# A change to a kernel

A Trainium2 kernel in raw Bass. Each change is traced through the code before it is run; then its result is given, and at the end why.

## The inputs

From the reference program:

~~~python
D_MODEL = 1024
BATCH = 1
SEQ = 256
DEPTH = 1
MEM_LEN = 256
DA_HEADS = 8
DA_HEAD_DIM = 64
DA_QK = DA_HEADS * 2 * DA_HEAD_DIM
DA_V = DA_HEADS * 2 * DA_HEAD_DIM
Q_BLOCK = 128
SSD_EXPAND = 2
SSD_INNER = SSD_EXPAND * D_MODEL
SSD_HEAD_DIM = 64
SSD_HEADS = SSD_INNER // SSD_HEAD_DIM
SSD_GROUPS = 4
SSD_HEADS_PER_GROUP = SSD_HEADS // SSD_GROUPS
SSD_STATE = 128
SSD_CONV = 4
SSD_CHUNK = 128
SSD_CONV_DIM = SSD_INNER + 2 * SSD_GROUPS * SSD_STATE
XA_HEADS = 4
XA_HEAD_DIM = D_MODEL // XA_HEADS
D_FF = 2816
N_BRANCH = 2
IN_SIZES = (DA_QK, DA_QK, DA_V, SSD_INNER, SSD_CONV_DIM, SSD_HEADS, N_BRANCH * D_MODEL)
IN_WIDTH = DA_QK + DA_QK + DA_V + SSD_INNER + SSD_CONV_DIM + SSD_HEADS + N_BRANCH * D_MODEL
NORM_EPS = 1e-6
SUBLN_EPS = 1e-5
HY_WIDTH = 512
HY_ORDER = 2
SHORT_CONV = 3
FILTER_EMB = 33
FILTER_HIDDEN = 64
DECAY_TARGET = 1e-2
FAST_DECAY = 0.3
SLOW_DECAY = 1.5
MIN_DECAY = math.log(DECAY_TARGET) / SLOW_DECAY
MLA_HEADS = 8
QK_NOPE = 64
V_DIM = 64
def setup_inputs(seed=0):
    out = dict(first_inputs(seed))
    for name, value in second_inputs(seed + 1).items():
        if name != "x":
            out[name + "_2"] = value
    return out
def setup_inputs(seed=0):
    import zlib
    import numpy as np
    out = dict(_drawn_inputs(seed))
    spreads = {}
    factors = {'ffn1_pre_g': 3.074,
     'ffn1_post_g': 4.753,
     'mix_post_g': 4.131,
     'b_gate': 8.0,
     'da_lambda_q1': 8.0,
     'da_subln_g': 6.563,
     'ssd_conv_b': 4.035,
     'ssd_norm_g': 5.479,
     'xa_pre_g': 4.973,
     'xa_post_g': 4.904,
     'mem_norm_g': 3.29,
     'ffn2_pre_g': 7.162,
     'ffn2_post_g': 8.0,
     'g_norm_2': 8.0,
     'b_gate_2': 21.402,
     'b_short_2': 8.0,
     'b_f1_2': 8.0,
     'freq_1_2': 8.0,
     'b_f2_2': 8.0,
     'freq_2_2': 8.0,
     'hy_bias_2': 5.097,
     'g_cq_2': 64.0,
     'w_uq_2': 3.772,
     'g_ckv_2': 64.0,
     'g_qn_2': 64.0,
     'g_kn_2': 64.0}
    for name, (base, spread) in spreads.items():
        noise = np.random.default_rng([zlib.crc32(name.encode()), seed]).standard_normal(out[name].shape)
        drawn = base * np.exp(spread * noise) if base else spread * noise
        out[name] = __import__('jax').numpy.asarray(drawn.astype(out[name].dtype))
    for name, factor in factors.items():
        out[name] = (out[name] * factor).astype(out[name].dtype)
    return out
~~~

## The kernel

This version passes the check below. Parts that the changes do not touch are left out, as marked.

~~~python
import math
from contextlib import ExitStack
import numpy as np
import concourse.bass as bass
from concourse import mybir
F32 = mybir.dt.float32
F32R = mybir.dt.float32r
I32 = mybir.dt.int32
ALU = mybir.AluOpType
ACT = mybir.ActivationFunctionType
AX = mybir.AxisListType
P = 128
SEQ = 256
TOK = SEQ // P
# ... lines 15 to 21 left out
DA_DIM = 64
SSD_INNER = 2048
SSD_HEADS = 32
SSD_GROUPS = 4
SSD_CONV = 4
# ... lines 27 to 34 left out
MLA_HEADS = 8
# ... lines 36 to 54 left out
    def add(stage, w, cols, kt=KD, row=0):
# ... lines 56 to 125 left out
FIRST_PARTS, SECOND_PARTS = 2, 2
# ... lines 127 to 142 left out
MIXED = [slice(0, 2), slice(2, 4), slice(4, 6), slice(6, 7), slice(7, 8)]
Y_TURNS = [4, 5, 6, 7, 0, 1, 2, 3]
POST = ["ffn1_post_g", "mix_post_g", "xa_post_g", "ffn2_post_g"]
def shape_constants():
    i = np.arange(P)
    upper = (i[:, None] <= i[None, :]).astype(np.float32)
    strict = (i[:, None] > i[None, :]).astype(np.float32)
    causal = np.where(strict.T > 0, np.float32(-1e30), np.float32(0))
    mask = np.concatenate([causal, np.zeros((P, P), np.float32), causal], axis=1)
    square = np.concatenate([np.eye(P, dtype=np.float32), upper, strict, mask], axis=1)
    w = 2 * np.pi * (np.arange(SEQ) + 0.5) / (2 * SEQ)
    s = np.arange(SEQ)
    def tiles(m):
        return np.ascontiguousarray(m.reshape(-1, P, m.shape[1]).transpose(1, 0, 2).astype(np.float32))
# ... lines 157 to 162 left out
    fold = ahead.copy()
# ... lines 164 to 178 left out
def program(nc, a, out):
    with ExitStack() as ctx:
        def sb(name, shape, dt=F32, scope=ctx):
            return scope.enter_context(nc.sbuf_tensor("sb_" + name, shape, dt))
        sems = {}
        def S(name):
# ... lines 185 to 191 stand in the diff
        xa_r = sb("xa_r", [P, TOK])
        fcols = sb("fcols", [FILTER_HIDDEN, 4])
        sub_g = sb("sub_g", [P, 1])
        ssq = sb("ssq", [P, TOK])
        post_ssq = sb("post_ssq", [P, TOK, 4])
        post_sum = sb("post_sum", [P, TOK])
        ssd_ssq = sb("ssd_ssq", [P, TOK, SSD_GROUPS])
        w_raw = [sb(f"w_raw{i}", [P, BLOCK]) for i in range(RING)]
        w_hi = [sb(f"w_hi{i}", [P, BLOCK], F32R) for i in range(STAGES)]
        w_lo = [sb(f"w_lo{i}", [P, BLOCK], F32R) for i in range(STAGES)]
        x = sb("x", [P, TOK, D])
        newton = sb("newton", [P, 3, 16])
        hT_hi = sb("hT_hi", [P, KD, SEQ], F32R)
        hT_lo = sb("hT_lo", [P, KD, SEQ], F32R)
        square = sb("square", [P, 6 * P])
        ident, upper, strict, causal = square[:, 0:P], square[:, P:2 * P], square[:, 2 * P:3 * P], square[:, 3 * P:]
        cols = sb("cols", [P, NCOLS])
        rows = sb("rows", [P, NROWS])
        c_ssq = sb("c_ssq", [P, 2, TOK])
        post_eps = sb("post_eps", [P, TOK])
# ... lines 212 to 218 left out
        def place(at, name, shape, dt=F32):
            with ExitStack() as here:
                places[0] += 1
                if at:
                    sb(f"before{places[0]}", [P, int(at * 256)], F32, here)
                return sb(name, shape, dt, here)
# ... lines 225 to 255 left out
        ssd_bF = place(48, "ssd_bF", [P, SSD_GROUPS, SEQ])
        ssd_cF = place(52, "ssd_cF", [P, SSD_GROUPS, SEQ])
        ssd_bT = place(56, "ssd_bT", [P, SSD_GROUPS, P])
        ssd_dtt = place(58, "ssd_dtt", [P, 6, TOK * SSD_HEADS])
        ssd_dt = place(59.5, "ssd_dt", [P, TOK, SSD_HEADS])
        ssd_A = place(59.75, "ssd_A", [P, TOK, SSD_HEADS])
        ssd_conv = place(60, "ssd_conv", [P, 2, 2, SEQ])
        ssd_xF = place(64, "ssd_xF", [P, 2, 2, SEQ])
        ssd_xdd = place(60, "ssd_xdd", [P, SSD_INNER])
# ... lines 265 to 274 stand in the diff
        ssd_t = place(97, "ssd_t", [P, 512])
        ssd_eA = place(99, "ssd_eA", [P, SSD_HEADS])
        ssd_decay = place(99.25, "ssd_decay", [P, SSD_HEADS])
        ssd_ecs = place(99.5, "ssd_ecs", [P, SSD_HEADS])
        da_v = place(60, "da_v", [P, TOK, D])
# ... lines 280 to 367 left out
        def full(eng, key, turn=0):
            bank, _, n, b = fills[key]
            if b is None:
                eng.wait_ge(bank_full[bank], n)
            else:
                eng.wait_ge(block_done, b + 1 + TURN * turn)
            return banks[bank]
        def read(ins, key):
            ins.then_inc(bank_read[fills[key][0]], 1)
        def wait_read(eng, key, turn=0):
            eng.wait_ge(bank_read[fills[key][0]], fills[key][1] + turn)
        block = ctx.enter_context(nc.Block())
        @block.tensor
        def _(pe):
            def claim(key, bank, b=None):
                if used[bank]:
                    pe.wait_ge(bank_read[bank], used[bank])
                used[bank] += 1
                if b is None:
                    filled[bank] += 1
                fills[key] = (bank, used[bank], filled[bank], b)
                return banks[bank]
# ... lines 390 to 395 left out
            def ends(ins, key):
                ins.then_inc(bank_full[fills[key][0]], 1)
# ... lines 398 to 472 left out
            def turn(o, src):
                return pe.transpose(o, src, ident)
# ... lines 475 to 525 left out
            def first_block():
# ... lines 527 to 529 left out
                for k in range(KD):
                    pe.wait_ge(S("x_odd" if k % 2 else "x_even"), k // 2 + 1)
                    if k % (KD // FIRST_PARTS) == 0:
                        part = k // (KD // FIRST_PARTS)
                        pe.wait_ge(w_landed[0] if part == FIRST_PARTS - 1 else S(f"part_landed0.{part}"), 16)
# ... lines 535 to 545 left out
            def ffn_part(n, norm):
# ... lines 547 to 559 left out
                def down_block(c, turn=0, parts=(512,), all_three=False):
# ... lines 561 to 563 left out
                    for k in range(2):
                        pe.wait_ge(S("ffn_lo"), FF_TILES * (n - 1) + 2 * c + 1 + k + 2 * turn)
                        for i in range(4):
# ... lines 567 to 577 left out
                            if c == PAIRS - 1 and k == 1 and i < 3:
                                ends(mm, f"down{n}.{i}")
# ... lines 580 to 602 left out
            hi, lo = weights(FIRST["dt"], KD, SSD_HEADS)
            o, ready = claim("dt", FIRST["dt"] % 3, FIRST["dt"]), norm_done(2)
            for k in range(KD):
                ready(k)
                mm = product(o[0:SSD_HEADS, 0:SEQ], hi[:, k, :], lo[:, k, :], hT_hi[:, k, :], hT_lo[:, k, :],
                             k == 0, k == KD - 1)
            mm.then_inc(block_done, 1)
            def dt_turn():
                wait_read(pe, "dt")
                o = claim("dtT", 5)
                for t in range(TOK):
                    mm = pe.transpose(o[:, t * SSD_HEADS:(t + 1) * SSD_HEADS], ssd_dtF[:, t * P:(t + 1) * P],
                                      ident[0:SSD_HEADS, 0:SSD_HEADS])
                ends(mm, "dtT")
            xbc, qkv, zb, gb = FIRST["xbc"], FIRST["qkv"], FIRST["z"], FIRST["gate"]
            def xbc_turn(i):
                pe.wait_ge(S("xbc_silu"), i + 1)
                o = claim(f"xT{i}", 3 + i % 2)
                for c in range(2):
                    if i < 8:
                        for t in range(TOK):
                            mm = turn(o[:, t * 256 + c * P:t * 256 + (c + 1) * P], ssd_xF[:, i % 2, c, t * P:(t + 1) * P])
# ... lines 625 to 652 stand in the diff
                    ends(pe.matmul(o[:], ssd_bT[:, g, :], ssd_xdd[:, g * 512:(g + 1) * 512], start=True, stop=True),
                         f"state{g}")
            def ssd_diag(u):
                c, g = divmod(u, SSD_GROUPS)
                pe.wait_ge(S("ssd_xdt"), 2 * c + g // 2 + 1)
                pe.wait_ge(S("ssd_M"), 2 * u + 2)
                o = claim(f"diag{u}", 7)
                for r in range(8):
                    for half in range(2):
                        rows = slice(half * 64, (half + 1) * 64)
                        at = r % 4 * P + half * 64
                        mm = pe.matmul(o[rows, r * 64:(r + 1) * 64], ssd_M[:, r // 4, at:at + 64],
                                       ssd_xdt[:, (8 * g + r) * 64:(8 * g + r + 1) * 64], start=True, stop=True)
                ends(mm, f"diag{u}")
                if c:
                    wait_read(pe, f"state{g}")
                    o = claim(f"yoff{g}", 6)
                    ends(pe.matmul(o[:], ssd_cF[:, g, P:2 * P], ssd_state[:, g, :], start=True, stop=True), f"yoff{g}")
            for i in range(12):
                if i < 8:
                    feature_block(f"qkv{i}", qkv + i, 2, hT_hi, hT_lo)
# ... lines 674 to 680 stand in the diff
                    ssd_unit(i - 1)
                if 2 <= i <= 9:
                    ssd_diag(i - 2)
            def da_scores(h):
                for j in range(2):
                    o = claim(f"das{h}.{j}", 3 + j)
                    r = slice(j * DA_DIM, (j + 1) * DA_DIM)
                    pe.matmul(o[:, 0:P], da_q[r, h, 0:P], da_k[r, h, 0:P], start=True, stop=True)
                    mm = pe.matmul(o[:, P:P + SEQ], da_q[r, h, P:SEQ], da_k[r, h, :], start=True, stop=True)
                    ends(mm, f"das{h}.{j}")
            def da_turn(h):
# ... lines 692 to 695 left out
                ends(mm, f"daT{h}")
            def da_out(h):
                wait_read(pe, f"daT{h}")
                o = claim(f"dao{h}", 6)
                e = slice(h * P, (h + 1) * P)
                pe.matmul(o[:, 0:P], da_PT[:, 0:P], da_v[:, 0, e], start=True, stop=True)
                pe.matmul(o[:, P:2 * P], da_PT[:, P:2 * P], da_v[:, 0, e], start=True, stop=False)
                ends(pe.matmul(o[:, P:2 * P], da_PT[:, 2 * P:3 * P], da_v[:, 1, e], start=False, stop=True), f"dao{h}")
            def y_turn(kp):
# ... lines 705 to 709 left out
                ends(mm, f"yT{kp}")
# ... lines 711 to 1046 left out
        def _(act):
            rounded = [SPLIT_FROM]
            def round_block(b, turn=0):
# ... lines 1050 to 1052 left out
                act.activation(w_hi[b % STAGES][:], w_raw[b % RING][:], ACT.Copy).then_inc(w_hi_in, 1)
            def round_second(part):
# ... lines 1055 to 1057 left out
                act.wait_ge(w_landed[1] if last else S(f"part_landed1.{part}"), 16)
                act.activation(w_hi[1][:, c], w_raw[1][:, c], ACT.Copy).then_inc(w_hi_in if last else S("part_hi"), 1)
# ... lines 1060 to 1066 left out
            def copy(key, dst, src):
                read(act.activation(dst, src, ACT.Copy), key)
# ... lines 1069 to 1082 left out
            def ffn_part(n):
# ... lines 1084 to 1087 left out
                def high(j, turn=0):
# ... lines 1089 to 1091 left out
                    act.activation(f["hi"][:, j % 2, :], f["act"][:, j % 2, :], ACT.Copy).then_inc(S("ffn_hi"), 1)
# ... lines 1093 to 1130 left out
                def mem_high(side):
                    act.wait_ge(S("mem_n"), 4 * side + 4)
                    k = slice(4 * side, 4 * side + 4)
                    act.activation(mem_hi[:, k, :], mem_T[:, k, :], ACT.Copy).then_inc(S("mem_hi"), 1)
# ... lines 1135 to 1174 left out
            for k in range(0, KD, 2):
                act.wait_ge(S(f"xT_in{k // (KD // FIRST_PARTS)}"), 16)
                act.activation(hT[:, k, :], hT[:, k, :], ACT.Copy, scale=first_g[:, k:k + 1]).then_inc(S("x_even"), 1)
            for side in range(2):
                act.wait_ge(S("x_even"), 2 * side + 2)
                act.wait_ge(S("x_odd"), 2 * side + 2)
                k = slice(4 * side, 4 * side + 4)
                act.activation(hT_hi[:, k, :], hT[:, k, :], ACT.Copy).then_inc(S("x_hi"), 1)
            for part in range(SECOND_PARTS):
                round_second(part)
# ... lines 1185 to 1194 left out
            for i in range(4):
# ... lines 1196 to 1198 left out
                o = full(act, f"kv{i}")
                copy(f"kv{i}", xa_k[:, 2 * i:2 * i + 2, :], two(o))
                after(FIRST["xa_k"] + i)
                if i == 2:
                    norm_high(2, "mix_pre_g", hT_hi)
# ... lines 1204 to 1222 stand in the diff
                    act.wait_ge(S("xbc_silu"), i - 1)
                for c in range(2):
                    ch = 2 * i + c
                    act.activation(ssd_conv[:, i % 2, c, :], o[:, c * SEQ:(c + 1) * SEQ], ACT.Identity,
                                   scale=col("ssd_conv_w", SSD_CONV * ch + SSD_CONV - 1),
                                   bias=col("ssd_conv_b", ch)).then_inc(S("conv_tap"), 1)
            for i in range(12):
                last_tap(i)
                after(FIRST["xbc"] + i)
# ... lines 1232 to 1238 stand in the diff
                    if i <= 8:
                        copy(f"xT{i - 1}", ssd_y[:, :, (i - 1) * 256:i * 256], two(o))
# ... lines 1241 to 1246 stand in the diff
                if i < 8:
                    copy(f"qkv{i}", (da_q if i < 4 else da_k)[:, 2 * h:2 * h + 2, :], two(o))
                else:
# ... lines 1250 to 1265 stand in the diff
            post_gain(1, POST[1])
            act.wait_ge(S("lam_dot"), 2)
            act.activation(da_lam[:, 2:4], da_lam[:, 0:2], ACT.Exp).then_inc(S("lam_exp"), 1)
            def da_exps(h):
                act.wait_ge(S("da_max"), h + 1)
                if h:
                    act.wait_ge(S("da_P"), 2 * h)
                for j in range(2):
                    for q in range(2):
                        c = slice(0, P) if q == 0 else slice(P, P + SEQ)
                        ins = act.activation(da_p[:, j, c], da_s[:, j, c], ACT.Exp, bias=da_st[:, 1, 2 * j + q:2 * j + q + 1],
                                             scale=DA_DIM ** -0.5, accum_out=da_st[:, 2, 2 * j + q:2 * j + q + 1])
                        ins.then_inc(S("da_exp"), 1)
            def da_rows(h):
# ... lines 1280 to 1285 left out
                copy(f"dao{h}", da_o[:, h, :, :], o[:, 0:SEQ].rearrange("p (t c) -> p t c", t=TOK))
            def da_columns(h):
                o = full(act, f"daT{h}")
                copy(f"daT{h}", da_PT[:], o[:, 0:384])
            def y_columns(k):
                return (hT_hi, hT_lo) if k < 8 else (y2_hi, y2_lo)
            def y_high(kp):
                o = full(act, f"yT{kp}")
                for i in range(2):
                    k = 2 * kp + i
                    ins = act.activation(y_columns(k)[0][:, k % 8, :], o[:, i * SEQ:(i + 1) * SEQ], ACT.Copy,
                                         scale=col("ssd_norm_g", k))
                ins.then_inc(S("y_hi"), 1)
            def gate_bias(i):
                o = full(act, f"gate{i}")
                for c in range(2):
                    ins = act.activation(mix_gate[:, 2 * i + c, :], o[:, c * SEQ:(c + 1) * SEQ], ACT.Identity,
                                         bias=col("b_gate", 2 * i + c))
                read(ins, f"gate{i}")
            def y_squares(t):
                act.wait_ge(S("ssd_yg"), t + 1)
                for g in range(SSD_GROUPS):
# ... lines 1308 to 1361 left out
            for i, c in enumerate(MIXED):
# ... lines 1363 to 1365 left out
                act.activation(mixed_hi[:, c, :], mg[:, c, :], ACT.Copy).then_inc(S("mixed_hi"), 1)
# ... lines 1367 to 1369 left out
            act.activation(late_hi[:], mem_T[:], ACT.Copy).then_inc(S("late_hi"), 1)
            hidden_sin(1)
            act.dma_start(decay[:].rearrange("p w d -> p (w d)"), a["c_decay"]).then_inc(S("decay_in"), 16)
            act.dma_start(bias_row[:], a["hy_bias"].unsqueeze(0)).then_inc(S("bias_in"), 16)
# ... lines 1374 to 1393 left out
            def xa_exps(h):
# ... lines 1395 to 1398 left out
                for q in range(2):
                    ins = act.activation(xa_p[:, h % 2, q, :], o[:, q * SEQ:(q + 1) * SEQ], ACT.Exp, bias=xa_st[:, h % 2, 1, q:q + 1],
                                         scale=xa_r[:, q:q + 1], accum_out=xa_st[:, h % 2, 2, q:q + 1])
# ... lines 1402 to 1405 left out
            def xa_high(h):
                o = full(act, f"xao{h}")
                act.activation(xa_hi[:, 2 * h:2 * h + 2, :], two(o), ACT.Copy).then_inc(S("xo_hi"), 1)
# ... lines 1409 to 1477 left out
            for i in range(4):
# ... lines 1479 to 1481 left out
                if i == 2:
                    for k in range(5):
# ... lines 1484 to 1486 left out
                        act.activation(dst, o[:, k % 2 * SEQ:(k % 2 + 1) * SEQ], ACT.Copy, scale=g).then_inc(S("c_hi"), 1)
# ... lines 1488 to 1512 left out
            def centre_tap(i):
                o = full(act, f"hy{i}")
                for c in range(2):
                    ch = 2 * i + c
                    act.activation(hyF[:, ch, :], o[:, c * SEQ:(c + 1) * SEQ], ACT.Identity, scale=col("w_short_2", 3 * ch + 1),
                                   bias=col("b_short_2", ch)).then_inc(S("hy_mid"), 1)
# ... lines 1519 to 1537 left out
            def mla_exps(h):
# ... lines 1539 to 1542 left out
                for q in range(2):
                    ins = act.activation(m_p[:, h % 2, q, :], o[:, q * SEQ:(q + 1) * SEQ], ACT.Exp, bias=m_st[:, 1, q:q + 1],
                                         scale=m_rs[:, q * MLA_HEADS + h:q * MLA_HEADS + h + 1],
                                         accum_out=m_sum[:, q, h:h + 1])
                read(ins, f"ms{h}")
            def gate_rows(i):
                o = full(act, f"gg{i}")
                for c in range(2):
                    ins = act.activation(gate2[:, 2 * i + c, :], o[:, c * SEQ:(c + 1) * SEQ], ACT.Identity,
                                         bias=col("b_gate_2", 2 * i + c))
# ... lines 1553 to 1560 left out
            for i in range(MLA_HEADS + 2):
# ... lines 1562 to 1572 left out
                if i == 7:
                    for c in range(HY_TILES):
                        wait_read(act, f"yt1.{c // 2}")
                        act.activation(hy_hi[:, c, :], hyF[:, c, :], ACT.Copy).then_inc(S("hy_hi"), 1)
# ... lines 1577 to 1585 left out
                if i in (4, 6, 8, 9):
                    c = (i - 3) // 2
                    wait_read(act, f"aT{c}")
                    act.activation(at_hi[:, c, :], z_at[:, c, :], ACT.Copy).then_inc(S("at_hi"), 1)
# ... lines 1590 to 1592 left out
            for i in range(4):
# ... lines 1594 to 1596 left out
                act.activation(hT_hi[:, 2 * i:2 * i + 2, :], mg2[:, 2 * i:2 * i + 2, :], ACT.Copy).then_inc(S("fin_hi"), 1)
            after(NBLOCK - 1)
        @block.vector
        def _(dve):
            step = [0]
            def link(ins):
                step[0] += 1
                ins.then_inc(S("vector_step"), 1)
                dve.wait_ge(S("vector_step"), step[0])
            ts, tt, stt = dve.tensor_scalar, dve.tensor_tensor, dve.scalar_tensor_tensor
            def f32(t):
                return t.bitcast(F32)
            lowered = [SPLIT_FROM]
            def low_block(b, turn=0):
                dve.wait_ge(w_hi_in, b + 1 - SPLIT_FROM + TURN * turn)
                tt(w_lo[b % STAGES][:], w_raw[b % RING][:], f32(w_hi[b % STAGES][:]), ALU.subtract).then_inc(w_lo_in, 1)
            def low_second(part):
# ... lines 1614 to 1617 left out
                tt(w_lo[1][:, c], w_raw[1][:, c], f32(w_hi[1][:, c]), ALU.subtract).then_inc(w_lo_in if last else S("part_lo"), 1)
# ... lines 1619 to 1648 left out
            def row_scale(src, dst, root):
                for t in range(TOK):
                    ts(dst[:, t, :], src[:, t, :], root[:, t:t + 1], None, ALU.mult).then_inc(S("xn_ready"), 1)
# ... lines 1652 to 1655 left out
            def ffn_root(n):
                row_root(n, xr[:])
                ts(post_eps[:], newton[:, 0, 0:2], EPS, None, ALU.mult).then_inc(S("root"), 1)
# ... lines 1659 to 1676 left out
            def fold_difference(t, n=slice(0, 2)):
# ... lines 1678 to 1681 left out
                else:
                    link(dif)
                    ts(kdif[0:1, t], behind[0:1], -1.0, None, ALU.mult).then_inc(S("folded"), 2)
# ... lines 1685 to 1691 left out
            def spectrum_pair(n, imag):
# ... lines 1693 to 1697 left out
                tt(spec[:, n, at + 1, :], o if imag else e, e if imag else o, ALU.subtract).then_inc(S("spec_on"), 1)
            def ffn_part(n):
# ... lines 1700 to 1744 left out
                if n == 1:
# ... lines 1746 to 1749 left out
                    def mem_low(side):
                        dve.wait_ge(S("mem_hi"), side + 1)
                        k = slice(4 * side, 4 * side + 4)
                        tt(mem_lo[:, k, :], mem_T[:, k, :], f32(mem_hi[:, k, :]), ALU.subtract).then_inc(S("mem_lo"), 1)
# ... lines 1754 to 1789 left out
            def residual(i_post, keys, y, last):
# ... lines 1791 to 1793 left out
                for t, c in ((0, slice(0, D)), (1, slice(0, D // 2)), (1, slice(D // 2, D))):
                    stt(x[:, t, c], y[:, t, c], rstd[:, 2 + t:3 + t], x[:, t, c], ALU.mult, ALU.add).then_inc(S("x_ready"), 1)
# ... lines 1796 to 1813 left out
            def each(src, reps):
                return src.unsqueeze(2).to_broadcast([P, src.shape[1], reps])
            dve.memset(zeros[:], 0.0).then_inc(S("zeros"), 1)
            dve.wait_ge(S("first_g_in"), 16)
            for k in range(1, KD, 2):
                dve.wait_ge(S(f"xT_in{k // (KD // FIRST_PARTS)}"), 16)
                ts(hT[:, k, :], hT[:, k, :], first_g[:, k:k + 1], None, ALU.mult).then_inc(S("x_odd"), 1)
            for side in range(2):
                dve.wait_ge(S("x_hi"), side + 1)
                k = slice(4 * side, 4 * side + 4)
                tt(hT_lo[:, k, :], hT[:, k, :], f32(hT_hi[:, k, :]), ALU.subtract).then_inc(S("x_lo"), 1)
            for part in range(SECOND_PARTS):
                low_second(part)
# ... lines 1827 to 1835 left out
            def causal_conv(i):
# ... lines 1837 to 1839 left out
                for c in range(2):
                    ch = 2 * i + c
                    u, v = o[:, c * SEQ:(c + 1) * SEQ], dst[:, c, :]
                    for j in range(1, taps):
                        ins = stt(v[:, j:SEQ], u[:, 0:SEQ - j], col("ssd_conv_w", taps * ch + taps - 1 - j), v[:, j:SEQ],
# ... lines 1845 to 1847 left out
                read(ins, key)
            def time_step(part):
                e, u, ln, c5 = ssd_dtt[:, 2], ssd_dtt[:, 3], ssd_dtt[:, 4], ssd_dtt[:, 5]
                if part == 0:
                    o = full(dve, "dtT")
                    read(tt(ssd_dtt[:, 0].rearrange("p (t h) -> p t h", t=TOK),
                            o[:, 0:TOK * SSD_HEADS].rearrange("p (t h) -> p t h", t=TOK),
                            row("ssd_dt_bias").unsqueeze(1).to_broadcast([P, TOK, SSD_HEADS]), ALU.add), "dtT")
                    wait_read(dve, "dtT")
                    link(ts(ssd_dtt[:, 1], ssd_dtt[:, 0], -1.0, None, ALU.mult))
                    tt(ssd_dtt[:, 1], ssd_dtt[:, 1], ssd_dtt[:, 0], ALU.min).then_inc(S("dt_abs"), 1)
                elif part == 1:
                    dve.wait_ge(S("dt_exp"), 2)
                    ts(u, e, 1.0, None, ALU.add).then_inc(S("dt_one"), 1)
                    dve.wait_ge(S("dt_one"), 1)
                    link(ts(c5, u, -1.0, None, ALU.add))
                    link(tt(c5, e, c5, ALU.subtract))
                    link(dve.reciprocal(ssd_dtt[:, 1], u))
                    link(tt(c5, c5, ssd_dtt[:, 1], ALU.mult))
                elif part == 2:
                    dve.wait_ge(S("dt_ln"), 1)
                    link(tt(ln, ln, c5, ALU.add))
# ... lines 1870 to 1886 stand in the diff
                    ssd_inputs(0, i - 10)
                causal_conv(i)
                low_after(FIRST["xbc"] + i)
            def ssd_steps(u):
# ... lines 1891 to 1900 stand in the diff
                yh, th = ys.rearrange("p (h d) -> p h d", d=64), ssd_t[:].rearrange("p (h d) -> p h d", d=64)
                link(tt(th, yh, each(row("ssd_D")[:, 8 * g:8 * g + 8], 64), ALU.mult))
                if between:
                    between()
                o = full(dve, f"diag{u}")
                read(tt(ys, o[:], ssd_t[:], ALU.add), f"diag{u}")
                wait_read(dve, f"diag{u}")
                if c:
                    o = full(dve, f"yoff{g}")
                    read(tt(th, o[:].rearrange("p (h d) -> p h d", d=64), each(ssd_ecs[:, 8 * g:8 * g + 8], 64), ALU.mult),
                         f"yoff{g}")
                    wait_read(dve, f"yoff{g}")
# ... lines 1913 to 1925 stand in the diff
                    if u:
                        dve.wait_ge(S("ssd_M"), 2 * u)
# ... lines 1928 to 1942 stand in the diff
            low_after(FIRST["qkv"] + 11)
            for j in range(2):
                dve.tensor_tensor_reduce(da_junk2[:, j, :], row(f"da_lambda_q{j + 1}"), row(f"da_lambda_k{j + 1}"), 1.0, 0.0,
                                         ALU.mult, ALU.add, da_lam[:, j:j + 1]).then_inc(S("lam_dot"), 1)
            ts(sub_g[:], col("da_subln_g"), 1.0 - LAM_INIT, None, ALU.mult).then_inc(S("sub_g"), 1)
            dve.wait_ge(S("lam_exp"), 1)
            link(tt(da_lam[:, 0:1], da_lam[:, 3:4], da_lam[:, 2:3], ALU.subtract))
            link(ts(da_lam[:, 0:1], da_lam[:, 0:1], -LAM_INIT, None, ALU.add))
            def da_max(h):
                for j in range(2):
                    key = f"das{h}.{j}"
                    o = full(dve, key)
                    read(tt(da_s[:, j, :], o[:, 0:384], causal, ALU.add), key)
# ... lines 1956 to 1960 left out
                ts(da_st[:, 1, :], da_st[:, 0, :], -DA_DIM ** -0.5, None, ALU.mult).then_inc(S("da_max"), 1)
            def da_probs(h):
                dve.wait_ge(S("da_exp"), 4 * h + 4)
                link(dve.reciprocal(da_st[:, 3, :], da_st[:, 2, :]))
                link(ts(da_st[:, 3, 2:4], da_st[:, 3, 2:4], da_lam[:, 0:1], None, ALU.mult))
                if h:
                    full(dve, f"daT{h - 1}")
                for q in range(2):
                    c = slice(0, P) if q == 0 else slice(P, P + SEQ)
                    link(ts(da_P[:, c], da_p[:, 0, c], da_st[:, 3, q:q + 1], None, ALU.mult))
                    stt(da_P[:, c], da_p[:, 1, c], da_st[:, 3, 2 + q:3 + q], da_P[:, c], ALU.mult, ALU.add)\
                        .then_inc(S("da_P"), 1)
            def y_low(kp):
                dve.wait_ge(S("y_hi"), Y_TURNS.index(kp) + 1)
                o = banks[fills[f"yT{kp}"][0]]
                for i in range(2):
                    k = 2 * kp + i
                    hi, lo = (hT_hi, hT_lo) if k < 8 else (y2_hi, y2_lo)
                    ins = stt(lo[:, k % 8, :], o[:, i * SEQ:(i + 1) * SEQ], col("ssd_norm_g", k), f32(hi[:, k % 8, :]),
                              ALU.mult, ALU.subtract)
                read(ins, f"yT{kp}")
            for i in range(16):
                if i < 8:
                    o = full(dve, f"z{i}")
                    read(dve.tensor_copy(ssd_z[:, :, i * 256:(i + 1) * 256], two(o)), f"z{i}")
                if i == 11:
                    dve.wait_ge(S("ssd_ssq"), TOK * SSD_GROUPS)
# ... lines 1988 to 2009 left out
            def o_norm():
                wait_read(dve, f"dao{DA_HEADS - 1}")
                dve.wait_ge(S("da_ssq"), TOK * DA_HEADS)
                dve.wait_ge(S("ssd_yn"), TOK * SSD_GROUPS)
                inverse_root(rstd[:], da_ssq[:].rearrange("p t h -> p (t h)"), TOK * DA_HEADS, 2 * DA_DIM, SUB_EPS)
                for t in range(TOK):
                    oh = da_o[:, :, t, :]
                    tt(oh, oh, each(rstd[:, t * DA_HEADS:(t + 1) * DA_HEADS], P), ALU.mult).then_inc(S("da_on"), 1)
# ... lines 2018 to 2040 left out
            def hidden_arg(i):
                arg, turns, r = hid[:, 2 * i, :], fil_t[:, 0, :], fil_t[:, 1, :]
                o = full(dve, f"hid{i}")
                bias, freq = fcols[:, 2 * i:2 * i + 1], fcols[:, 2 * i + 1:2 * i + 2]
# ... lines 2045 to 2051 left out
                ts(arg, r, PI_BELOW, -PI_BELOW, ALU.min, ALU.max).then_inc(S("hid_arg"), 1)
            for i, c in enumerate(MIXED):
# ... lines 2054 to 2063 left out
                tt(mixed_lo[:, c, :], mg[:, c, :], f32(mixed_hi[:, c, :]), ALU.subtract).then_inc(S("mixed_lo"), 1)
# ... lines 2065 to 2069 left out
            tt(late_lo[:], mem_T[:], f32(late_hi[:]), ALU.subtract).then_inc(S("late_lo"), 1)
# ... lines 2071 to 2078 left out
            def softmax_max(key, st, scale, sem):
                o = full(dve, key)
                link(dve.tensor_reduce(st[:, 0, :], two(o), AX.X, ALU.max))
                stt(st[:, 1, :], st[:, 0, :], -1.0, scale[:], ALU.mult, ALU.mult).then_inc(S(sem), 1)
            def softmax_scale(key, st, p, sem):
                wait_read(dve, key)
                link(dve.reciprocal(st[:, 3, :], st[:, 2, :]))
                for q in range(2):
                    ts(p[:, q, :], p[:, q, :], st[:, 3, q:q + 1], None, ALU.mult).then_inc(S(sem), 1)
# ... lines 2088 to 2125 left out
            for t in range(TOK):
                ts(cq[:, t, :], cq[:, t, :], rstd[:, 4 + t:5 + t], None, ALU.mult).then_inc(S("c_ready"), 1)
                ts(ckv[:, t, :], ckv[:, t, :], rstd[:, 6 + t:7 + t], None, ALU.mult).then_inc(S("c_ready"), 1)
# ... lines 2129 to 2223 left out
            def hyena_unfold(n):
                re, im = (spec[:, n, 0, :], spec[:, n, 1, :]), (spec[:, n, 2, :], spec[:, n, 3, :])
                tt(uT[:, 0, :], re[0], re[1], ALU.add).then_inc(S("hy_yf"), 1)
                tt(hy_im[:, 0, :], im[0], im[1], ALU.subtract).then_inc(S("hy_yf"), 1)
                tt(uT[:, 1, :], re[0], re[1], ALU.subtract).then_inc(S("hy_yf"), 1)
# ... lines 2229 to 2237 left out
            def softmax_rows(h):
                o = full(dve, f"ms{h}")
                link(dve.tensor_reduce(m_st[:, 0, :], two(o), AX.X, ALU.max))
                scale = m_rs[:].rearrange("p (t h) -> p t h", t=TOK)[:, :, h]
                stt(m_st[:, 1, :], m_st[:, 0, :], -1.0, scale, ALU.mult, ALU.mult).then_inc(S("m_max"), 1)
# ... lines 2243 to 2252 left out
            def at_low(c):
                dve.wait_ge(S("at_hi"), c + 1)
                tt(at_lo[:, c, :], z_at[:, c, :], f32(at_hi[:, c, :]), ALU.subtract).then_inc(S("at_lo"), 1)
# ... lines 2256 to 2277 left out
            for i in range(MLA_HEADS + 2):
# ... lines 2279 to 2291 left out
                elif i == 7:
                    at_scale(2)
                    hyena_gate(1)
                    for j in range(HY_TILES):
                        dve.wait_ge(S("hy_hi"), j + 1)
                        tt(hy_lo[:, j, :], hyF[:, j, :], f32(hy_hi[:, j, :]), ALU.subtract).then_inc(S("hy_lo"), 1)
# ... lines 2298 to 2350 left out
        def _(sp):
            n = KD // FIRST_PARTS
            for b, parts in ((0, FIRST_PARTS), (1, SECOND_PARTS), (2, 1)):
                for part in range(parts):
                    if b == 0:
                        sp.dma_start(hT[:, part * n:(part + 1) * n, :].rearrange("p k c -> p (k c)"),
                                     a["xT"][:, part * n * SEQ:(part + 1) * n * SEQ]).then_inc(S(f"xT_in{part}"), 16)
                    c = slice(part * (BLOCK // parts), (part + 1) * (BLOCK // parts))
                    sp.dma_start(w_raw[b][:, c], a["w"][b][:, c])\
                        .then_inc(w_landed[b] if part == parts - 1 else S(f"part_landed{b}.{part}"), 16)
            for t in range(TOK):
                sp.dma_start(x[:, t, :], a["x"][t * P:(t + 1) * P, :]).then_inc(S(f"x_in{t}"), 16)
            sp.dma_start(ident, a["c_square"][:, 0:P]).then_inc(S("ident_in"), 16)
# ... lines 2364 to 2385 left out
def kernel(**inputs):
# ... lines 2387 to 2393 left out
    for n, (_, w, first, kt, columns) in enumerate(BLOCKS):
        rows = given[w][0][first:first + kt * P].reshape(kt, P, -1).transpose(1, 0, 2)
        width = sum(c for _, c in columns)
        part = stream[n, :, 0:kt * width].reshape(P, kt, width)
# ... lines 2398 to 2420 left out
~~~

## The check

Each version is built for the chip and then run in the instruction-level simulator with its race detector on. The run must end, and the outputs must be finite and agree with the reference within bounds. A version can fail by a data race, a semaphore race, a deadlock, NaN or inf, wrong values, a read of memory that it has not written, or a refusal by the build. The simulator fills memory that was never written with NaN and refuses most reads of bytes that still belong to an earlier tile.

## Change 1, to the kernel above

~~~diff
--- before.py
+++ after.py
@@ -185,7 +185,7 @@
             if name not in sems:
                 sems[name] = ctx.enter_context(nc.semaphore("s_" + name))
             return sems[name]
-        strict_r = sb("strict_r", [P, P], F32R)
+        ones_r = sb("ones_r", [P, P], F32R)
         rstd = sb("rstd", [P, 16])
         m_ssq = sb("m_ssq", [P, TOK * MLA_HEADS])
         xr = sb("xr", [P, TOK])
@@ -265,10 +265,12 @@
         ssd_xdt = place(68, "ssd_xdt", [P, SSD_INNER])
         ssd_state = place(76, "ssd_state", [P, SSD_GROUPS, 512])
         ssd_cb = place(84, "ssd_cb", [P, P])
-        ssd_uA_hi = place(85, "ssd_uA_hi", [P, 2, 512], F32R)
-        ssd_uA_lo = place(100, "ssd_uA_lo", [P, 2, 512], F32R)
-        ssd_A_hi = place(84.5, "ssd_A_hi", [P, TOK, SSD_HEADS], F32R)
-        ssd_A_lo = place(84.75, "ssd_A_lo", [P, TOK, SSD_HEADS])
+        ssd_cs_at = place(85, "ssd_cs_at", [3 * SSD_HEADS, 2, 512], F32R)
+        ssd_cs3 = place(100, "ssd_cs3", [P, TOK, 3, SSD_HEADS], F32R)
+        ssd_cs = place(100.75, "ssd_cs", [P, 3, SSD_HEADS])
+        ssd_cs_rest = place(101.25, "ssd_cs_rest", [P, TOK, SSD_HEADS])
+        ssd_heads = place(101.5, "ssd_heads", [3 * SSD_HEADS, SSD_HEADS])
+        ssd_cs_rows = place(102, "ssd_cs_rows", [3 * SSD_HEADS, SEQ], F32R)
         ssd_dtF = place(97, "ssd_dtF", [SSD_HEADS, SEQ])
         ssd_L = place(89, "ssd_L", [P, 2, 512])
         ssd_M = place(93, "ssd_M", [P, 2, 512])
@@ -625,28 +627,37 @@
                     else:
                         mm = turn(o[:, c * P:(c + 1) * P], ssd_bF[:, 2 * (i - 8) + c, 0:P])
                 ends(mm, f"xT{i}")
+            def ssd_sums():
+                pe.wait_ge(S("ssd_A"), 2)
+                o = claim("sums", 5)
+                pe.matmul(o[:, 0:2 * SSD_HEADS], upper, ssd_A[:].rearrange("p t h -> p (t h)"), start=True, stop=True)
+                ends(pe.matmul(o[:, 2 * SSD_HEADS:3 * SSD_HEADS], strict, ssd_A[:, 0, :], start=True, stop=True), "sums")
+            def ssd_sum_rows():
+                pe.wait_ge(S("ssd_cs3"), 1)
+                o = claim("csT", 6)
+                for t in range(TOK):
+                    mm = turn(o[0:3 * SSD_HEADS, t * P:(t + 1) * P],
+                              ssd_cs3[:, t].rearrange("p w h -> p (w h)").bitcast(F32))
+                ends(mm, "csT")
             for i in range(12):
                 feature_block(f"xbc{i}", xbc + i, 2, hT_hi, hT_lo)
                 if i == 0:
                     dt_turn()
                 if 1 <= i <= 10:
                     xbc_turn(i - 1)
-            def ssd_sums():
-                pe.wait_ge(S("ssd_A"), 2)
-                o = claim("sums", 3)
-                pe.matmul(o[:, 0:SSD_HEADS], upper, ssd_A[:, 1, :], start=True, stop=True)
-                ends(pe.matmul(o[:, SSD_HEADS:2 * SSD_HEADS], strict, ssd_A[:, 0, :], start=True, stop=True), "sums")
-                pe.wait_ge(S("strict_r"), 1)
+                if i == 8:
+                    ssd_sums()
+                elif i == 10:
+                    ssd_sum_rows()
             def ssd_unit(u):
                 c, g = divmod(u, SSD_GROUPS)
                 o = claim(f"cb{u}", 3)
                 ends(pe.matmul(o[:, 0:P], ssd_bF[:, g, c * P:(c + 1) * P], ssd_cF[:, g, c * P:(c + 1) * P],
                                start=True, stop=True), f"cb{u}")
                 for q in range(2):
-                    pe.wait_ge(S("ssd_uA"), 2 * u + q + 1)
+                    pe.wait_ge(S("ssd_cs_at"), 2 * u + q + 1)
                     o = claim(f"seg{u}.{q}", 4 + q)
-                    pe.matmul(o[:], strict_r[:], ssd_uA_hi[:, q, :], start=True, stop=False)
-                    ends(pe.matmul(o[:], strict_r[:], ssd_uA_lo[:, q, :], start=False, stop=True), f"seg{u}.{q}")
+                    ends(pe.matmul(o[:], ones_r[0:3 * SSD_HEADS, :], ssd_cs_at[:, q, :], start=True, stop=True), f"seg{u}.{q}")
                 if c == 0:
                     pe.wait_ge(S("ssd_xdd"), 1)
                     o = claim(f"state{g}", 6)
@@ -674,7 +685,6 @@
                 else:
                     token_block(f"qkv{i}", qkv + i, 256, hT_hi, hT_lo)
                 if i == 0:
-                    ssd_sums()
                     for j in range(10):
                         wait_read(pe, f"xT{j}")
                 if 1 <= i <= 8:
@@ -1204,19 +1214,15 @@
             o = full(act, "dt")
             copy("dt", ssd_dtF[:], o[0:SSD_HEADS, 0:SEQ])
             act.wait_ge(S("small_in"), 48)
-            act.activation(strict_r[:], strict, ACT.Copy).then_inc(S("strict_r"), 1)
             after(FIRST["dt"])
             act.activation(ssd_eA[:], row("ssd_A_log"), ACT.Exp).then_inc(S("dt_exp"), 1)
             def time_step(part):
                 if part == 0:
                     act.wait_ge(S("dt_abs"), 1)
                     act.activation(ssd_dtt[:, 2], ssd_dtt[:, 1], ACT.Exp).then_inc(S("dt_exp"), 1)
-                elif part == 1:
+                else:
                     act.wait_ge(S("dt_one"), 1)
                     act.activation(ssd_dtt[:, 4], ssd_dtt[:, 3], ACT.Ln).then_inc(S("dt_ln"), 1)
-                else:
-                    act.wait_ge(S("ssd_A"), 2)
-                    act.activation(ssd_A_hi[:], ssd_A[:], ACT.Copy).then_inc(S("ssd_A_hi"), 1)
             def last_tap(i):
                 o = full(act, f"xbc{i}")
                 if i >= 2:
@@ -1232,7 +1238,7 @@
                 wait_read(act, f"xbc{i}")
                 dst = ssd_xF[:, i % 2] if i < 8 else (ssd_bF if i < 10 else ssd_cF)[:, 2 * (i % 2):2 * (i % 2) + 2]
                 act.activation(dst, ssd_conv[:, i % 2], ACT.Silu).then_inc(S("xbc_silu"), 1)
-                if i in (2, 4, 6):
+                if i in (2, 4):
                     time_step(i // 2 - 1)
                 if 1 <= i <= 10:
                     o = full(act, f"xT{i - 1}")
@@ -1241,6 +1247,9 @@
                     else:
                         copy(f"xT{i - 1}", ssd_bT[:, 2 * (i - 9):2 * (i - 9) + 2, :],
                              two(o)[:, 0, :].rearrange("p (c l) -> p c l", c=2))
+                if i == 10:
+                    o = full(act, "csT")
+                    copy("csT", ssd_cs_rows[:], o[0:3 * SSD_HEADS, 0:SEQ])
             for i in range(12):
                 o = full(act, f"qkv{i}")
                 h = i % 4
@@ -1250,16 +1259,14 @@
                     copy(f"qkv{i}", da_v[:, :, h * 256:(h + 1) * 256], two(o))
                 after(FIRST["qkv"] + i)
                 if i == 0:
-                    o = full(act, "sums")
-                    act.activation(ssd_ecs[:], o[:, 0:SSD_HEADS], ACT.Exp).then_inc(S("ssd_ecs"), 1)
-                    read(act.activation(ssd_decay[:], o[:, SSD_HEADS:2 * SSD_HEADS], ACT.Exp), "sums")
+                    wait_read(act, "sums")
+                    act.activation(ssd_decay[:], ssd_cs[:, 2, :], ACT.Exp).then_inc(S("ssd_ecs"), 1)
+                    act.activation(ssd_ecs[:], ssd_cs[:, 1, :], ACT.Exp).then_inc(S("ssd_ecs"), 1)
                 if 1 <= i <= 8:
                     u = i - 1
                     for q in range(2):
-                        o = full(act, f"seg{u}.{q}")
-                        if u:
-                            act.wait_ge(S("ssd_M"), 2 * (u - 1) + q + 1)
-                        read(act.activation(ssd_L[:, q, :], o[:], ACT.Exp), f"seg{u}.{q}")
+                        wait_read(act, f"seg{u}.{q}")
+                        act.activation(ssd_L[:, q, :], ssd_L[:, q, :], ACT.Exp).then_inc(S("ssd_L"), 1)
                     if u < SSD_GROUPS:
                         o = full(act, f"state{u}")
                         copy(f"state{u}", ssd_state[:, u, :], o[:])
@@ -1870,17 +1877,28 @@
                     link(stt(ssd_dt[:].rearrange("p t h -> p (t h)"), ssd_dtt[:, 0], 0.0, ln, ALU.max, ALU.add))
                     for t in range(TOK):
                         stt(ssd_A[:, t, :], ssd_dt[:, t, :], -1.0, ssd_eA[:], ALU.mult, ALU.mult).then_inc(S("ssd_A"), 1)
-                else:
-                    dve.wait_ge(S("ssd_A"), 2)
-                    dve.wait_ge(S("ssd_A_hi"), 1)
-                    link(tt(ssd_A_lo[:], ssd_A[:], f32(ssd_A_hi[:]), ALU.subtract))
+            def sum_parts():
+                o = full(dve, "sums")
+                read(dve.tensor_copy(ssd_cs[:].rearrange("p w h -> p (w h)"), o[:, 0:3 * SSD_HEADS]), "sums")
+                wait_read(dve, "sums")
+                cs = ssd_cs[:, 0:TOK, :]
+                link(dve.tensor_copy(ssd_cs3[:, :, 0, :], cs))
+                link(tt(ssd_cs_rest[:], cs, f32(ssd_cs3[:, :, 0, :]), ALU.subtract))
+                link(dve.tensor_copy(ssd_cs3[:, :, 1, :], ssd_cs_rest[:]))
+                tt(ssd_cs3[:, :, 2, :], ssd_cs_rest[:], f32(ssd_cs3[:, :, 1, :]), ALU.subtract).then_inc(S("ssd_cs3"), 1)
+                for j in range(3):
+                    r = slice(j * SSD_HEADS, (j + 1) * SSD_HEADS)
+                    link(dve.tensor_copy(ssd_heads[r, :], ident[r, r]))
+                link(ts(ones_r[:], strict, 0.0, 1.0, ALU.mult, ALU.add))
             def ssd_inputs(c, half):
                 h, e = slice(half * 16, half * 16 + 16), slice(half * 1024, half * 1024 + 1024)
                 tt(ssd_xdt[:, e].rearrange("p (h d) -> p h d", d=64), ssd_y[:, c, e].rearrange("p (h d) -> p h d", d=64),
                    each(ssd_dt[:, c, h], 64), ALU.mult).then_inc(S("ssd_xdt"), 1)
             for i in range(12):
-                if i % 2 and i < 8:
+                if i in (1, 3, 5):
                     time_step(i // 2)
+                if i == 9:
+                    sum_parts()
                 if i >= 10:
                     for j in range(4 * (i - 10), 4 * (i - 9)):
                         wait_read(dve, f"xT{j}")
@@ -1891,10 +1909,17 @@
                 c, g = divmod(u, SSD_GROUPS)
                 for q in range(2):
                     h = 8 * g + 4 * q
-                    for u_A, A in ((ssd_uA_hi, f32(ssd_A_hi[:])), (ssd_uA_lo, ssd_A_lo[:])):
-                        ins = tt(u_A[:, q, :].rearrange("p (h l) -> p h l", h=4), upper.unsqueeze(1).to_broadcast([P, 4, P]),
-                                 each(A[:, c, h:h + 4], P), ALU.mult)
-                    ins.then_inc(S("ssd_uA"), 1)
+                    shape = [3 * SSD_HEADS, 4, P]
+                    tt(ssd_cs_at[:, q, :].rearrange("p (h l) -> p h l", h=4),
+                       f32(ssd_cs_rows[:, c * P:(c + 1) * P]).unsqueeze(1).to_broadcast(shape),
+                       ssd_heads[:, h:h + 4].unsqueeze(2).to_broadcast(shape), ALU.mult).then_inc(S("ssd_cs_at"), 1)
+            def seg_rows(u):
+                c, g = divmod(u, SSD_GROUPS)
+                for q in range(2):
+                    h = 8 * g + 4 * q
+                    o = full(dve, f"seg{u}.{q}")
+                    read(tt(ssd_L[:, q, :].rearrange("p (h l) -> p h l", h=4), o[:].rearrange("p (h l) -> p h l", h=4),
+                            each(ssd_cs[:, c, h:h + 4], P), ALU.subtract), f"seg{u}.{q}")
             def ssd_rows(u, between=None):
                 c, g = divmod(u, SSD_GROUPS)
                 ys = ssd_y[:, c, g * 512:(g + 1) * 512]
@@ -1913,13 +1938,14 @@
                     link(tt(ys, ys, ssd_t[:], ALU.add))
             for i in range(10):
                 wait_read(dve, f"xT{i}")
+            wait_read(dve, "csT")
             ssd_steps(0)
             dve.wait_ge(S("ssd_xdt"), 2)
-            wait_read(dve, "sums")
+            dve.wait_ge(S("ssd_ecs"), 1)
             tt(ssd_xdd[:].rearrange("p (h d) -> p h d", d=64), ssd_xdt[:].rearrange("p (h d) -> p h d", d=64),
                each(ssd_decay[:], 64), ALU.mult).then_inc(S("ssd_xdd"), 1)
             low_after(FIRST["qkv"])
-            dve.wait_ge(S("ssd_ecs"), 1)
+            dve.wait_ge(S("ssd_ecs"), 2)
             for i in range(1, 10):
                 if i <= 8:
                     u = i - 1
@@ -1928,15 +1954,16 @@
                     o = full(dve, f"cb{u}")
                     read(tt(ssd_cb[:], o[:, 0:P], upper, ALU.mult), f"cb{u}")
                     wait_read(dve, f"cb{u}")
+                    seg_rows(u)
                 if i >= 2:
                     ssd_rows(i - 2, (lambda: ssd_inputs(1, 0)) if i == 4 else None)
                 if i == 5:
                     ssd_inputs(1, 1)
                 if i <= 8:
                     for q in range(2):
-                        wait_read(dve, f"seg{u}.{q}")
-                        tt(ssd_M[:, q, :].rearrange("p (h l) -> p h l", h=4), ssd_L[:, q, :].rearrange("p (h l) -> p h l", h=4),
-                           ssd_cb[:].unsqueeze(1).to_broadcast([P, 4, P]), ALU.mult).then_inc(S("ssd_M"), 1)
+                        dve.wait_ge(S("ssd_L"), 2 * u + q + 1)
+                        stt(ssd_M[:, q, :].rearrange("p (h l) -> p h l", h=4), ssd_L[:, q, :].rearrange("p (h l) -> p h l", h=4),
+                            1.0, ssd_cb[:].unsqueeze(1).to_broadcast([P, 4, P]), ALU.min, ALU.mult).then_inc(S("ssd_M"), 1)
                     if u < 7:
                         ssd_steps(u + 1)
                 low_after(FIRST["qkv"] + i)
~~~

### Trace

1. Hunks in order, without judgement.
- `strict_r` becomes `ones_r`, same shape.
- `ssd_uA_hi/lo` and `ssd_A_hi/lo` go. In come `ssd_cs_at` (85), `ssd_cs3` (100), `ssd_cs` (100.75), `ssd_cs_rest` (101.25), `ssd_heads` (101.5) and `ssd_cs_rows` (102).
- PE: `ssd_sums` moves to xbc trip 8, bank 5, 96 columns. `ssd_sum_rows` is added at trip 10, bank 6. Each seg is one matmul with K=96 and waits on `ssd_cs_at`.
- ACT: the strict copy and the third `time_step` go. A `csT` copy is added at trip 10. `ssd_decay` and `ssd_ecs` are read from SBUF. Exp works in place on `ssd_L` and increments `ssd_L`.
- DVE: `sum_parts` at trip 9, a new `ssd_steps`, `seg_rows`, waits on `csT`, `ssd_ecs` 1 then 2 and `ssd_L`, and M built by min then mult.

2. Placement. `int(at * 256)` F32 elements make `at` a KiB count. `ssd_cs_at` has 1024 elements = 4096 B, 85 to 89, where `ssd_L` begins. `ssd_cs3` has 192 elements = 768 B and ends at 100.75. `ssd_cs` has 96 = 384 B and ends at 101.125. `ssd_cs_rest` has 64 = 256 B, 101.25 to 101.5. `ssd_heads` takes 128 B. `ssd_cs_rows` has 256 = 1024 B, 102 to 103. All of the 100 group lies inside the old `ssd_uA_lo` range 100 to 104, and `ssd_ecs` ends at 99.625. No printed neighbour overlaps. The group is now written from xbc trip 9 instead of after the loop; earlier tenants of 100 to 104 are declared in left-out lines, so nothing can be charged there.

3. Does the algebra survive? `upper[k,l]` is k<=l, so the first sums matmul gives column `t*32+h` = the cumulative sum of A over chunk t. The second gives the sum over k>s for chunk 0, which is the old decay. Hence `ssd_cs[:,1]` feeds `ssd_ecs` and `ssd_cs[:,2]` feeds `ssd_decay`, as before. Old seg[s,l] was the sum over s<k<=l, that is cs[l]-cs[s]. New: the row of ones times masked rows gives cs[l] on every partition, and `seg_rows` subtracts `ssd_cs[:, c, h:h+4]`. These are equal.

4. Splitting and masking. The transposed partition is w*32+h. `ssd_heads[r, :]` copies `ident[r, r]` for r = 0:32, 32:64, 64:96, so head h selects rows h, 32+h and 64+h: exactly the three parts. All partitions 0 to 95 of `ssd_heads`, `ssd_cs_rows` and `ones_r` are written. The parts are value, residue and second residue, so their fp32 sum recovers cs to fp32 accuracy. The copy to `ssd_cs_rows` rounds values already rounded.

5. What happens for l<s? cs falls, so the difference is positive and Exp may become large or infinite. `1.0 ... ALU.min, ALU.mult` clamps it to 1 before the multiply, and `ssd_cb` is already zeroed by `upper`; 1*0 = 0. An unclamped inf*0 would be NaN, but the order min then mult avoids it. A checker that objects to an intermediate inf in `ssd_L` would still matter; the stated check asks for finite outputs. The size of A is not printed, so this stays a residual risk.

6. Are the constants landed? DVE reads `strict` and `ident`, and PE reads `upper` and `strict`. ACT waits `small_in` 48 before `dt_exp`; DVE waits `dt_exp` 2 before making `ssd_A`; PE waits `ssd_A` 2. The chain remains without `strict_r`. `ones_r` is finished by `link` before `ssd_steps(0)` increments `ssd_cs_at`, on which PE waits.

7. Time-step order. DVE parts 0, 1, 2 run at trips 1, 3, 5; ACT parts at 2 (`2//2-1`=0) and 4 (1). Part 2 waits `dt_ln` 1, given at ACT trip 4. `ssd_A` reaches 2 at DVE trip 5, before PE trip 8.

8. Could the xbc loop lock? PE trip 8 needs `xbc_silu` 8 (ACT trip 7), then fills sums. At DVE trip 9 `sum_parts` waits, of other engines' work, for that only. `ssd_cs3` reaches 1 there, before conv 9. PE trip 10 does xT9 (needs silu 10, ACT trip 9), then waits `ssd_cs3` 1, already reachable. ACT trip 10 consumes xT9 then csT, the same order as PE. DVE waits csT after its loop. No cycle.

9. Banks. Bank 5: dtT, sums, seg0.1 onward; each claim waits for the preceding read. Bank 6: csT read by ACT, then state0. Bank 4: xT9, then seg0.0. DVE now reads seg, ACT reads state, and each count is gated by the next claim, so no two increments compete. Two DVE reads of seg follow `full`, which comes from matmul completion.

10. `ssd_L` across engines. For u=0 DVE writes L[q], `read` increments bank 4+q, ACT waits `wait_read`, exponentiates in place and increments `ssd_L` to 1, 2. DVE waits 2u+q+1. For u=1 DVE waits `ssd_M` 2 before `seg_rows`, so the former M read of L is complete; ACT's write is covered by `ssd_L` 2. For u=7 the counts are 15, 16. The removed ACT wait on `ssd_M` is replaced by this.

11. `ssd_cs_at` reuse: `ssd_steps(u+1)` follows `full(seg u.q)`, so PE's read is done. PE waits 2u+q+1, up to 16. PE diag still waits M, and DVE rewrites M only after `full(diag)` of the previous unit in `ssd_rows`.

12. `ssd_xdd` (60 to 68) covers `ssd_conv` and `ssd_xF`. The old guard was the sums read by ACT. The new guard is `ssd_ecs` 1, incremented by the decay Exp in qkv trip 0, after silu 11; the Trainium skill describes ScalarE's queue as strict FIFO. The xT waits cover PE's turns. `ssd_ecs` 1 covers `ssd_decay`, first in order, and 2 covers `ssd_ecs`.

13. In the qkv loop DVE trip i waits seg(i-1), which PE can issue from steps already given; ACT's Exp on `ssd_L` itself waits only for `seg_rows`, placed before `ssd_rows`; PE diag waits the previous trip's M. Progress holds on trips 1, 4 and 8.

14. Legality. The K=96, N=512 matmul fills one bank, with both operands F32R. The two-input `ssd_steps` operands both start at partition 0. The `ssd_heads` copies have one input. GpSimd touches no PSUM here. The stt has one scalar and two SBUF tensors of three dims. VectorE reads only one PSUM input in `seg_rows`.

15. Forecast: the riskiest access is the in-place `ssd_L` shared by DVE and ACT, closed by `wait_read(act, f"seg{u}.{q}")` and `dve.wait_ge(S("ssd_L"), 2 * u + q + 1)`. What remains is the intermediate overflow of step 5 and unseen tenants of 100 to 104. A pass is expected.

Verdict before the run: it passes the check (chance of passing: 77 in 100).

### Result

The version produced NaN or inf.

~~~text
NonfiniteError: dt.float32@sb_ssd_L_set+512:[[1024, 128], [1, 512]]_acted has 2256 nonfinite elements, 3.4423828125%
~~~

## Trying a fix

Step 5 found it: Exp overflows where l<s. The message's +512 is `ssd_L[:, 1, :]`; `[1024, 128], [1, 512]` is its 65536 elements, and 2256 nonfinite ones are the printed 3.44%. The clamp at `ssd_M` comes after the Exp; `seg_rows` must bound its input.

~~~diff
--- before.py
+++ after.py
@@ -1919,6 +1919,7 @@
                     h = 8 * g + 4 * q
                     o = full(dve, f"seg{u}.{q}")
-                    read(tt(ssd_L[:, q, :].rearrange("p (h l) -> p h l", h=4), o[:].rearrange("p (h l) -> p h l", h=4),
-                            each(ssd_cs[:, c, h:h + 4], P), ALU.subtract), f"seg{u}.{q}")
+                    link(tt(ssd_L[:, q, :].rearrange("p (h l) -> p h l", h=4), o[:].rearrange("p (h l) -> p h l", h=4),
+                            each(ssd_cs[:, c, h:h + 4], P), ALU.subtract))
+                    read(ts(ssd_L[:, q, :], ssd_L[:, q, :], 0.0, None, ALU.min), f"seg{u}.{q}")
             def ssd_rows(u, between=None):
                 c, g = divmod(u, SSD_GROUPS)
~~~

Every Exp input is now at most 0, so its result is at most 1. Kept entries have differences at or below 0 apart from rounding, and the others meet the zeros of `upper`. `link` completes the subtraction before the in-place minimum, whose `read` still gives one increment per bank, so no `bank_read` count moves. The left risk is a second fault, such as accuracy or a race, that the overflow hid. Chance of passing: 86 in 100.

The patched version passed the check.

The pass confirms that the overflow was the message's fault, and shows no second fault under this check; the patched version was not run on a chip. It cures the fault and keeps the change. It adds a DVE instruction and a `link` wait per half, so the second half's subtraction starts only after the first half's is done. `ALU.min` at `ssd_M` is no longer needed against overflow.

## Why change 1 failed

The deciding rule is the check's own list: a version fails by "NaN or inf", and the run shows that this includes a scratch result that a later instruction clamps. Before the change `upper` masked A ahead of the matmul with `strict_r`, so for l<s the sum was empty and Exp gave 1.

On a chip likely only the checker objects: min would turn +inf or a huge value into 1, and `ssd_cb` is already 0 there. The Trainium skill's ScalarE page gives +Inf→+Inf for exp; what Exp returns on overflow and what VectorE's min makes of inf were not run.

The trace in hindsight. Step 5 stood at the fault. It saw that Exp "may become large or infinite", then left it as a residual risk, noting that "the stated check asks for finite outputs" and that the size of A is not printed. The check's list of failures also names "NaN or inf" without limiting it to the outputs, and the later clamp could protect only M and not the Exp result.

Step 3 was false at its end. "These are equal" holds only for l>=s. The old sum over s<k<=l is empty, hence 0, for l<s, while the new difference is positive. Setting l=0, s=127 in both formulas shows it: 0 before, minus the sum of 127 negative A values now. An average size of about 0.7 per token is enough to pass 88.7, above which an fp32 exponential overflows. The new `ALU.min` with 1.0 was itself a sign that values above 1 were expected from Exp. Step 15 then ranked the ordering of `ssd_L` above this.

The ordering in steps 10 and 11 holds against the printed lines.

To carry over. When a masked sum is replaced by a difference of prefix sums before an exponential, evaluate the masked-out pairs as well: a clamp after the exponential does not keep the exponential's own result finite, and this checker inspects that result.
